# A change to a kernel

A Trainium2 kernel in Tile. Each change is traced through the code before it is run; then its result is given, and at the end why.

## The inputs

From the reference program:

~~~python
D_MODEL = 1024
BATCH = 1
SEQ = 1024
DEPTH = 1
DEC_BATCH = 8
DEC_SEQ = 16
PAST_LEN = 512
CHUNK = 64
EPS = 1e-6
LRU_WIDTH = D_MODEL // 2
LRU_BLOCKS = 8
LRU_BLOCK_W = LRU_WIDTH // LRU_BLOCKS
CONV_W = 4
LRU_C = 8.0
N_HEADS = 8
N_KV_HEADS = 2
HEAD_DIM = 64
ATTN_WIDTH = N_HEADS * HEAD_DIM
N_IDX_HEADS = 8
IDX_DIM = 64
TOPK_MAX = 256
Q_BLOCK = 128
ROPE_THETA = 10000.0
D_FF = ((8 * D_MODEL // 3 + 255) // 256) * 256
PROJ_SIZES = (LRU_WIDTH, LRU_WIDTH, N_HEADS * HEAD_DIM, N_KV_HEADS * HEAD_DIM,
              N_KV_HEADS * HEAD_DIM, N_IDX_HEADS * IDX_DIM, IDX_DIM, N_IDX_HEADS)
D_IN = sum(PROJ_SIZES)
kernel_name = "hymba_rglru_dsa_streaming_step"
_drawn_inputs = setup_inputs
def setup_inputs(seed: int = 0) -> dict:
    key = jax.random.key(seed)
    ks = jax.random.split(key, 24)
    f32 = jnp.float32
    nrm = lambda kk, shape, s: jax.random.normal(kk, shape, f32) * s
    a8 = jax.random.uniform(ks[10], (LRU_WIDTH,), f32, 0.9, 0.999)
    a_base = a8 ** (1.0 / LRU_C)
    return {
        "x_prompt": nrm(ks[0], (BATCH, SEQ, D_MODEL), 1.0),
        "x_sample": nrm(ks[1], (DEC_BATCH, DEC_SEQ, D_MODEL), 1.0),
        "cache_k": nrm(ks[2], (DEC_BATCH, PAST_LEN, N_KV_HEADS, HEAD_DIM), 1.0),
        "cache_v": nrm(ks[3], (DEC_BATCH, PAST_LEN, N_KV_HEADS, HEAD_DIM), 1.0),
        "cache_kidx": nrm(ks[4], (DEC_BATCH, PAST_LEN, IDX_DIM), 1.0),
        "state_h": nrm(ks[5], (DEC_BATCH, LRU_WIDTH), 0.5),
        "state_conv": nrm(ks[6], (DEC_BATCH, CONV_W - 1, LRU_WIDTH), 1.0),
        "norm_mix": 1.0 + nrm(ks[7], (D_MODEL,), 0.01),
        "w_in": nrm(ks[8], (D_MODEL, D_IN), D_MODEL ** -0.5),
        "conv_w": nrm(ks[9], (CONV_W, LRU_WIDTH), CONV_W ** -0.5),
        "conv_b": nrm(ks[11], (LRU_WIDTH,), 0.01),
        "w_rg": nrm(ks[12], (LRU_BLOCKS, LRU_BLOCK_W, LRU_BLOCK_W), LRU_BLOCK_W ** -0.5),
        "b_rg": nrm(ks[13], (LRU_BLOCKS, LRU_BLOCK_W), 0.01),
        "w_ig": nrm(ks[14], (LRU_BLOCKS, LRU_BLOCK_W, LRU_BLOCK_W), LRU_BLOCK_W ** -0.5),
        "b_ig": nrm(ks[15], (LRU_BLOCKS, LRU_BLOCK_W), 0.01),
        "lru_lambda": jnp.log(a_base) - jnp.log1p(-a_base),
        "q_norm": 1.0 + nrm(ks[16], (HEAD_DIM,), 0.01),
        "k_norm": 1.0 + nrm(ks[17], (HEAD_DIM,), 0.01),
        "w_out": nrm(ks[18], (LRU_WIDTH + ATTN_WIDTH, D_MODEL), (LRU_WIDTH + ATTN_WIDTH) ** -0.5),
        "norm_ffn": 1.0 + nrm(ks[19], (D_MODEL,), 0.01),
        "w_ffn_in": nrm(ks[20], (D_MODEL, 2 * D_FF), D_MODEL ** -0.5),
        "w_ffn_out": nrm(ks[21], (D_FF, D_MODEL), D_FF ** -0.5),
    }
def setup_inputs(seed=0):
    import zlib
    import numpy as np
    out = dict(_drawn_inputs(seed))
    spreads = {}
    factors = {'norm_mix': 4.606,
     'b_rg': 34.59,
     'b_ig': 28.382,
     'q_norm': 8.0,
     'k_norm': 5.671,
     'norm_ffn': 31.77,
     'conv_b': 3.801}
    for name, (base, spread) in spreads.items():
        noise = np.random.default_rng([zlib.crc32(name.encode()), seed]).standard_normal(out[name].shape)
        drawn = base * np.exp(spread * noise) if base else spread * noise
        out[name] = __import__('jax').numpy.asarray(drawn.astype(out[name].dtype))
    for name, factor in factors.items():
        out[name] = (out[name] * factor).astype(out[name].dtype)
    return out
~~~

## The kernel

This version passes the check below. Parts that the changes do not touch are left out, as marked.

~~~python
from contextlib import ExitStack
import numpy as np
import concourse.bass as bass
import concourse.tile as tile
from concourse import mybir
from concourse._compat import with_exitstack
F32 = mybir.dt.float32
F32R = mybir.dt.float32r
BF16 = mybir.dt.bfloat16
I32 = mybir.dt.int32
AF = mybir.ActivationFunctionType
ALU = mybir.AluOpType
AX = mybir.AxisListType
PSUM = bass.MemoryType.PSUM
D = 1024
ND = 8
NT = 9
NP = 8
DFF = 2816
NF = DFF // 128
LW = 512
EPS = 1e-6
BIG = float(2.0 ** 100)
LOW = -3.0e38
PAST = 512
NB = 8
TS = 16
KS = PAST + TS
class Kernel:
    def __init__(self, ctx, tc, I, O):
        self.ctx, self.tc, self.I, self.O = ctx, tc, I, O
        self.nc = tc.nc
        self.pe = 0.0
        self.clock = 0.0
    def run(self, streams, width, side=(), carry=(), drain=True):
        todo = list(streams)[::-1]
        act = list(carry)
# ... lines 38 to 68 left out
    def mm(self, out, lhsT, rhs, start, stop):
        n = 1
        for v in rhs.shape[1:]:
            n *= v
        self.pe += max(n, 256 if lhsT.shape[-1] > 64 else 128) / 2400.0
        self.nc.tensor.matmul(out, lhsT, rhs, start=start, stop=stop)
    def tr(self, out, in_):
        self.pe += 0.109
        n = in_.shape[0]
        self.nc.tensor.transpose(out, in_, self.ident[0:n, 0:n])
    def ps(self, n=512, name="ps"):
        return self.psum.tile([128, 512], F32, tag="b", name=name)
    def hi(self, out, in_, eng="act"):
        nc = self.nc
        if eng == "act":
            nc.scalar.activation(out, in_, AF.Copy)
        elif eng == "pool":
            nc.gpsimd.tensor_scalar(out, in_, 1.0, 0.0, op0=ALU.mult, op1=ALU.add)
        else:
            nc.vector.tensor_copy(out, in_)
    def lo(self, out, in_, hi, eng="dve"):
        e = self.nc.vector if eng == "dve" else self.nc.gpsimd
        e.tensor_tensor(out, in_, hi.bitcast(F32), op=ALU.subtract)
    def split(self, out, in_, he="act", le="dve"):
        self.hi(out[:, 0], in_, he)
        self.lo(out[:, 1], in_, out[:, 0], le)
    def mm3(self, out, lh, ll, rh, rl, start, stop):
        self.mm(out, ll, rh, start, False)
        self.mm(out, lh, rl, False, False)
        self.mm(out, lh, rh, False, stop)
    def newton_rsqrt(self, out, v, pool, w):
        nc = self.nc
        r = pool.tile([128, w], F32, tag="nr0", name="nr0")
        t = pool.tile([128, w], F32, tag="nr1", name="nr1")
        nc.scalar.activation(r, v, AF.Sqrt)
        nc.vector.reciprocal(r, r)
        nc.vector.tensor_tensor(t, r, r, op=ALU.mult)
        nc.vector.tensor_tensor(t, t, v, op=ALU.mult)
        nc.vector.tensor_scalar(t, t, -0.5, 1.5, op0=ALU.mult, op1=ALU.add)
        nc.vector.tensor_tensor(out, r, t, op=ALU.mult)
    def build(self, upto=99):
        ctx, tc, nc, I, O = self.ctx, self.tc, self.nc, self.I, self.O
        L = "left"
        R = "right"
        self.psum = ctx.enter_context(tc.tile_pool(name="psum", bufs=8, space=PSUM))
        self.const = ctx.enter_context(tc.tile_pool(name="const", bufs=1, side=L))
        self.dram = ctx.enter_context(tc.tile_pool(name="dram", bufs=1, space=bass.MemoryType.DRAM))
        right, yst, mid, hst, kist = (ExitStack() for _ in range(5))
        pool = lambda st, name, side, bufs=1: st.enter_context(tc.tile_pool(name=name, bufs=bufs, side=side))
        self.raw = pool(right, "raw", R, 2)
        self.wr = pool(right, "wr", R, 8)
# ... lines 120 to 124 left out
        self.vhl = vk_p.tile([128, NT, 2, 128], F32R, name="vhl")
        self.kn = vk_p.tile([128, NT, 128], F32, name="kn")
        self.kss = vk_p.tile([128, NT, 2], F32, name="kss")
        self.wi = vk_p.tile([128, NT, 8], F32, name="wi")
        self.yF = yF_p.tile([128, 4, 1152], F32, name="yF")
        self.ki1 = ki_p.tile([128, 1152], F32R, name="ki1")
        self.ki2 = ki_p.tile([128, 1152], F32R, name="ki2")
        self.h = [h_p.tile([128, ND, 2, 384], F32R, tag="h", name=f"h{t}") for t in range(3)]
        def close():
            for st in (kist, hst, mid, yst, right):
                st.close()
        wqi = []
        with tc.tile_pool(name="t1a", bufs=2, side=R) as tp:
            g, wk = self.load_kv_weights(tp)
            self.run([self.norm_kv(i, tp, g, wk) for i in range(NT)], 3, [self.load_512(1792, wqi)])
        s_p = pool(mid, "s", R)
        self.tk_p = pool(mid, "tk", R)
        self.s = {i: s_p.tile([128, KS if i == NP else 128 * (i + 1)], F32, name=f"s{i}") for i in range(2, NT)}
        groups = [self.tk_group(n, t, a) for n, (t, a) in enumerate(self.TK)]
        self.jk = [self.tk_p.tile([128, 1024], BF16, name=f"jk{a}") for a in range(2)]
        self.scored, self.masked, self.tk_done = set(), {0, 1}, set()
        self.qst = {}
        self.m_free, self.m_turn, self.m_next, self.m_extra = self.M_BUFS, 0, 0, None
        side = [self.topk(g, p) for g, p in zip(groups, self.TK_PACE)]
        with tc.tile_pool(name="q12", bufs=1, side=R) as q12:
            q1s = q12.tile([128, NB, 8, TS], F32R, name="q1s")
            q2s = q12.tile([64, NB, 8, TS], F32R, name="q2s")
            with tc.tile_pool(name="t1b", bufs=2, side=R) as tp:
                side = self.run([self.index(i, tp, wqi, q1s, q2s) for i in self.INDEX_ORDER], 3, side)
            with tc.tile_pool(name="si", bufs=2, side=R) as tp:
# ... lines 155 to 160 left out
        if upto < 2:
            return close()
        with tc.tile_pool(name="lru", bufs=1, side=R) as tp:
            side = self.run(self.lru(tp), 2, side)
# ... lines 165 to 168 left out
        self.qn = q_p.tile([128, NT, 512], F32, name="qn")
        with tc.tile_pool(name="tq", bufs=2, side=R) as tp:
            side = self.run(self.q_proj(tp), 3, side)
        hst.close()
        acc_p = ctx.enter_context(tc.tile_pool(name="acc", bufs=1, side=L))
        self.acc = [acc_p.tile([128, D], F32, name=f"acc{i}") for i in range(NT)]
        k_p = pool(mid, "kst", R)
        self.k1 = k_p.tile([128, 2, 1024], F32R, name="k1")
        self.k2 = k_p.tile([128, 2, 1024], F32R, name="k2")
        self.ksT = k_p.tile([128, 2, 128], F32R, name="ksT")
        with tc.tile_pool(name="woa", bufs=2, side=L) as tp:
            w = self.load_wout([[(0, c * 128, 128)] for c in range(4)])
            side = self.run([self.out_tile(i, w, tp, True) for i in range(NT)], 2, side + [self.k_rope(tp)])
        if upto < 4:
            return close()
        wb = []
        with tc.tile_pool(name="att", bufs=2, side=R) as tp:
            self.m_extra = 0
            self.mask01 = tp.tile([128, 256], F32, name="mask01", bufs=1)
            nc.gpsimd.memset(self.mask01, 0.0)
            nc.gpsimd.memset(self.mask01[0:64, 192:256], -BIG)
            att = lambda order: [self.attn(i, kv, tp) for i in order for kv in range(2)]
            with tc.tile_pool(name="smp", bufs=2, side=L) as sp:
                x = self.sample_prep(sp)
                side, carry = self.run([self.sample_attn(b, sp, *x) for b in range(NB)] + att(self.ATT_FIRST), 2, side,
                                       drain=False)
            self.run(att(self.ATT_REST), 2, side + [self.load_wb(wb)], carry)
        mid.close()
        if upto < 5:
            return close()
        hf_p = ctx.enter_context(tc.tile_pool(name="hf", bufs=3, side=L))
        self.hf = [hf_p.tile([128, ND, 2, 384], F32R, tag="hf", name=f"hf{t}") for t in range(3)]
        self.fw = ctx.enter_context(tc.tile_pool(name="fw", bufs=2, side=L))
        with tc.tile_pool(name="wob", bufs=2, side=L) as tp:
            self.gf = tp.tile([128, D], F32, name="gffn", bufs=1)
            nc.sync.dma_start(self.gf, I["norm_ffn"][None, :].to_broadcast([128, D]))
            self.run([self.out_tile(i, wb, tp, False) for i in range(NT)], 3)
        yst.close()
        if upto < 6:
            return close()
        with tc.tile_pool(name="ffn", bufs=2, side=R) as tp:
            self.ffn(tp)
        close()
    INDEX_ORDER = (2, 3, 4, 5, 6, 7, 8)
    M_BUFS = 8
    ATT_FIRST = (0, 1)
    ATT_REST = (2, 3, 4, 5, 6, 7)
    def consts(self):
        nc, I, c = self.nc, self.I, self.const
        self.ident = c.tile([128, 128], F32, name="ident")
        nc.sync.dma_start(self.ident, I["ident"])
    def wload(self, src_ap, shape, eng=None):
        t = self.raw.tile([128] + shape, F32, tag="raw", name="raw")
        (eng or self.nc.sync).dma_start(t, src_ap)
        return t
    def wslot(self, shape):
        return self.wr.tile([128] + shape, F32R, tag="w", name="w")
    def norm_T(self, x, xs, g, hT, off, tp):
        nc = self.nc
        ss = tp.tile([128, 2], F32, tag="ss", name="ss", bufs=4)
        sq = xs if xs is not x else tp.tile([128, D], BF16, tag="sqj", name="sqj", bufs=1)
        nc.scalar.activation(sq, x, AF.Square, accum_out=ss[:, 0:1])
        nc.vector.tensor_scalar(ss[:, 0:1], ss[:, 0:1], 1.0 / D, EPS, op0=ALU.mult, op1=ALU.add)
        self.newton_rsqrt(ss[:, 1:2], ss[:, 0:1], tp, 1)
        nc.vector.scalar_tensor_tensor(xs, x, ss[:, 1:2], g, op0=ALU.mult, op1=ALU.mult)
        yield 4.5
        for q in range(2):
            pt = self.ps()
            for j in range(4):
                d = 4 * q + j
                self.tr(pt[:, j * 128:(j + 1) * 128], xs[:, d * 128:(d + 1) * 128])
            p3 = pt.rearrange("p (a t) -> p a t", a=4)
            hi = hT[:, 4 * q:4 * q + 4, 0, off:off + 128]
            nc.scalar.activation(hi, p3, AF.Copy)
            nc.vector.tensor_tensor(hT[:, 4 * q:4 * q + 4, 1, off:off + 128], p3, hi.bitcast(F32), op=ALU.subtract)
    def tables(self, pool, i):
        t = pool.tile([128, 2, 64], F32, tag="tab", name="tab", bufs=2)
        self.nc.sync.dma_start(t, self.I["rope"][i].rearrange("p (a d) -> p a d", a=2))
        return t
    def rope(self, out, x, tab, H, pool, e1="dve", e2="pool", e3="dve", x1=None, bufs=2):
        nc = self.nc
        E = {"dve": nc.vector, "pool": nc.gpsimd}
        t2 = pool.tile([128, H, 64], F32, tag="rp", name="rp", bufs=bufs)
        E[e1].tensor_tensor(out, x if x1 is None else x1, tab[:, None, 0, :].to_broadcast([128, H, 64]), op=ALU.mult)
        for a, b in ((0, 32), (32, 0)):
            E[e2].tensor_tensor(t2[:, :, a:a + 32], x[:, :, b:b + 32],
                                tab[:, None, 1, a:a + 32].to_broadcast([128, H, 32]), op=ALU.mult)
        E[e3].tensor_tensor(out, out, t2, op=ALU.add)
    def h_lhs(self, i, d, x):
        return self.h[i // 3][:, d, x, (i % 3) * 128:(i % 3) * 128 + 128]
    def load_kv_weights(self, tp):
        nc, I = self.nc, self.I
        g = tp.tile([128, D], F32, name="gmix", bufs=1)
        self.x0 = tp.tile([128, D], F32, tag="x", name="x", bufs=4)
        nc.sync.dma_start(self.x0, self.x_src(0))
        nc.sync.dma_start(g, I["norm_mix"][None, :].to_broadcast([128, D]))
        wk = tp.tile([128, ND, 2, 328], F32R, name="wk", bufs=1)
        w_in = I["w_in"].rearrange("(d p) n -> p d n", p=128)
        for q in range(4):
            t = self.raw.tile([128, 2, 328], F32, tag="raw", name="raw")
# ... lines 269 to 273 left out
    def norm_kv(self, i, tp, g, wk):
        nc, I, O = self.nc, self.I, self.O
        if i:
            x = tp.tile([128, D], F32, tag="x", name="x", bufs=4)
# ... lines 278 to 286 left out
        kv = tp.tile([128, 328], F32, tag="kv", name="kv")
        nc.scalar.activation(kv, pk[:, :328], AF.Copy)
        tab = self.tables(tp, i)
        kr = tp.tile([128, 64], F32, tag="kr", name="kr")
        self.rope(kr[:, None, :], kv[:, None, 256:320], tab, 1, tp, "dve", "pool", "dve")
        nc.gpsimd.tensor_scalar(self.kn[:, i, :], kv[:, 0:128], 1.0, 0.0, op0=ALU.mult, op1=ALU.add)
        sq = tp.tile([128, 128], F32, tag="sq", name="sq")
# ... lines 294 to 306 left out
    def stack_keys(self, src, k1, k2):
        nc = self.nc
        pt = self.ps()
        self.tr(pt[0:64, 0:128], src)
        p = pt[0:64, 0:128]
        nc.scalar.activation(k1[0:64], p, AF.Copy)
        nc.scalar.activation(k2[64:128], p, AF.Copy)
        nc.vector.tensor_tensor(k1[64:128], p, k1[0:64].bitcast(F32), op=ALU.subtract)
        nc.vector.tensor_tensor(k2[0:64], p, k1[0:64].bitcast(F32), op=ALU.subtract)
    def load_512(self, c0, out):
        w_in = self.I["w_in"].rearrange("(d p) n -> p d n", p=128)
        for q in range(4):
            t = self.wload(w_in[:, 2 * q:2 * q + 2, c0:c0 + 512], [2, 512])
            for o in range(2):
                w = self.wslot([2, 512])
                self.split(w, t[:, o, :])
                out.append(w)
                yield 2.0
    def index(self, i, tp, w, q1s, q2s):
# ... lines 326 to 333 left out
        qs = tp.tile([128, 8, 64], F32, tag="qs", name="qs", bufs=1)
        qr = tp.tile([128, 8, 64], F32, tag="qr", name="qr")
        nc.scalar.activation(qs, p3, AF.Copy)
        self.rope(qr, qs, tab, 8, tp, x1=p3, bufs=1)
        yield 3.5
        if i == NP:
            for half in range(2):
# ... lines 341 to 348 left out
                nc.vector.tensor_tensor(q1s[0:64, :, hs, :].rearrange("p b h t -> p h b t"), p,
                                        qh.bitcast(F32), op=ALU.subtract)
            return
        qe, qo = self.stack_queries(qr.rearrange("p h d -> p (h d)"), 4, tp)
        yield 2.0
        W = 128 * (i + 1)
# ... lines 355 to 357 left out
        for hh in range(8):
            for c in range(nch):
# ... lines 360 to 363 left out
                r = tp.tile([128, 512], F32, tag="relu", name="relu", bufs=3)
# ... lines 365 to 372 left out
    def stack_queries(self, src, npair, tp, tag="qeo"):
# ... lines 374 to 378 left out
        qeo = tp.tile([128, 2, n], F32R, tag=tag, name="qeo")
# ... lines 380 to 385 left out
    def qk(self, out, qe, qo, j, k1, k2):
        mm = self.mm
        sl = slice((j // 2) * 128, (j // 2) * 128 + 128)
        if j % 2 == 0:
            mm(out, qe[:, sl], k1, True, False)
            mm(out, qe[64:128, sl], k2[64:128], False, True)
        else:
            mm(out, qo[:, sl], k2, True, False)
            mm(out, qo[0:64, sl], k1[0:64], False, True)
    def sample_sel(self, tp):
        nc = self.nc
        self.e16 = tp.tile([128, TS], F32, name="e16", bufs=1)
        nc.vector.tensor_reduce(self.e16, self.ident.rearrange("p (h q) -> p q h", h=8), axis=AX.X, op=ALU.add)
        self.wiT = tp.tile([128, NB], F32, name="wiT", bufs=1)
        wd = self.dram.tile([NB, TS, 8], F32, name="wd")
        nc.sync.dma_start(wd.rearrange("b q h -> (b q) h"), self.wi[:, NP, :])
        for h in range(8):
            nc.sync.dma_start(self.wiT[h * TS:(h + 1) * TS, :], wd[:, :, h].rearrange("b q -> q b"))
        return [self.ps(), self.ps()]
    def sample_index(self, b, tp, q1s, q2s, acc):
        nc, I = self.nc, self.I
        H = KS // 2
        ck = tp.tile([128, 4, 64], F32, tag="ck", name="ck", bufs=3)
        nc.sync.dma_start(ck, I["cache_kidx"][b].rearrange("(a p) d -> p a d", p=128))
        sel = tp.tile([128, 2, 128], F32R, tag="sel", name="sel")
        nc.gpsimd.memset(sel.bitcast(F32), 0.0)
        wsel = tp.tile([128, TS], F32, tag="wsel", name="wsel")
# ... lines 413 to 419 left out
        kb = tp.tile([128, KS], F32R, tag="kb", name="kb")
        nc.scalar.activation(kb[0:64, :PAST], pt[0:64, :], AF.Copy)
        nc.vector.tensor_tensor(kb[64:128, :PAST], pt[0:64, :], kb[0:64, :PAST].bitcast(F32), op=ALU.subtract)
        new = slice(1024 + TS * b, 1024 + TS * b + TS)
        nc.gpsimd.tensor_scalar(kb[:, PAST:], self.ki1[:, new].bitcast(F32), 1.0, 0.0, op0=ALU.mult, op1=ALU.add)
        yield 2.0
        rs = []
        for c in range(2):
            sl = slice(c * H, (c + 1) * H)
            pc = self.ps()
            o = pc[:, :H]
            self.mm(o, q1s[:, b].rearrange("p h t -> p (h t)"), kb[:, sl], True, False)
            self.mm(o, q2s[:, b].rearrange("p h t -> p (h t)"), kb[0:64, sl], False, True)
            r = tp.tile([128, 2, H], F32R, tag="sr", name="sr", bufs=3)
            nc.scalar.activation(r[:, 0], o, AF.Relu)
            nc.vector.scalar_tensor_tensor(r[:, 1], o, 0.0, r[:, 0].bitcast(F32), op0=ALU.max, op1=ALU.subtract)
            rs.append(r)
        yield 1.5
        for c in range(2):
            self.mm3(acc[c][:, :H], sel[:, 0], sel[:, 1], rs[c][:, 0], rs[c][:, 1], b == 0, b == NB - 1)
    TK = (((2, 3, 4), True), ((8,), False), ((5, 6), True), ((7,), False))
    TK_PACE = (5.0, 2.0, 8.0, 6.0)
    TK_AFTER = (None, None, 0, 1)
    def tk_group(self, n, tiles, act):
        nc, tp = self.nc, self.tk_p
        g = dict(tiles=tiles, act=act, n=len(tiles), id=n)
        for dt, names in ((I32, ("cand", "cx", "d")), (F32, ("cnt", "kk", "v", "c", "t"))):
            a = tp.tile([128, len(names), len(tiles)], dt, name=f"tk{n}_{names[0]}")
            for x, nm in enumerate(names):
                g[nm] = a[:, x]
        for j, i in enumerate(tiles):
            k, w = (132, KS) if i == NP else (256, 128 * (i + 1))
            nc.gpsimd.memset(g["kk"][:, j:j + 1], float(2 * k - 1 - w if act else k))
        nc.gpsimd.memset(g["cand"], 0)
        if act:
            nc.vector.tensor_scalar(g["cand"], g["cand"], -2 ** 31, None, op0=ALU.bitwise_xor)
        return g
    def topk(self, g, pace):
        nc = self.nc
        cand = g["cand"]
        after = self.TK_AFTER[g["id"]]
        while not self.scored.issuperset(g["tiles"]) or (after is not None and after not in self.tk_done):
            yield 1.0
        for b in range(31, -1, -1):
            if 0 < b < 31:
                nc.vector.tensor_scalar(g["cx"], cand, 1 << (b - 1), None, op0=ALU.bitwise_xor)
            for j, i in enumerate(g["tiles"]):
                s = self.s[i]
                w = s.shape[1]
                t = cand.bitcast(F32)[:, j:j + 1]
                if g["act"]:
                    nc.scalar.activation(self.jk[1][:, :w], s, AF.Sign, bias=t, accum_out=g["cnt"][:, j:j + 1])
                else:
                    nc.vector.tensor_scalar(self.jk[0][:, :w], s, t, None, op0=ALU.is_ge, op1=ALU.add,
                                            accum_out=g["cnt"][:, j:j + 1])
            nc.vector.scalar_tensor_tensor(g["d"], g["cnt"], 0.0, g["kk"], op0=ALU.add, op1=ALU.is_lt)
            if b == 31:
                nc.vector.tensor_scalar(g["d"], g["d"], 31, 31, op0=ALU.logical_shift_left,
                                        op1=ALU.arith_shift_right)
                nc.vector.scalar_tensor_tensor(cand, g["d"], 1 << 30, cand, op0=ALU.bitwise_xor, op1=ALU.bitwise_xor)
            else:
                nc.vector.scalar_tensor_tensor(cand, g["d"], b, g["cx"] if b else cand,
                                               op0=ALU.logical_shift_left, op1=ALU.bitwise_xor)
            yield pace
        self.tk_done.add(g["id"])
        self.topk_threshold(g)
        yield pace
        for j in range(g["n"]):
            if self.m_extra is not None:
                while not self.m_free:
                    yield 0.5
                self.m_free -= 1
                self.m_extra += 1
            self.topk_mask(g, j)
            self.masked.add(g["tiles"][j])
            yield pace
    def topk_threshold(self, g):
        nc = self.nc
        v, c, t, T = g["v"], g["c"], g["t"], g["cand"].bitcast(F32)
        if not g["act"]:
            nc.vector.tensor_copy(v, T)
            return
        nc.vector.tensor_scalar(v, T, -1.0, None, op0=ALU.mult)
        for j, i in enumerate(g["tiles"]):
            w = self.s[i].shape[1]
            nc.vector.tensor_scalar(self.jk[0][:, :w], self.s[i], v[:, j:j + 1], None, op0=ALU.is_gt, op1=ALU.add,
                                    accum_out=c[:, j:j + 1])
        nc.vector.tensor_scalar(c, c, 256.0, 2.0 ** -24 * (1 + 2.0 ** -20), op0=ALU.is_ge, op1=ALU.mult)
        nc.vector.scalar_tensor_tensor(t, v, -1.0, v, op0=ALU.mult, op1=ALU.max)
        nc.vector.tensor_tensor(t, t, c, op=ALU.mult)
        nc.vector.tensor_tensor(v, v, t, op=ALU.add)
        nc.vector.scalar_tensor_tensor(t, v, -1.0, v, op0=ALU.mult, op1=ALU.max)
        nc.vector.tensor_scalar(t, t, 1.1754944e-38, None, op0=ALU.is_gt)
        nc.vector.tensor_tensor(v, v, t, op=ALU.mult)
    def topk_mask(self, g, j):
        nc = self.nc
        i = g["tiles"][j]
        s = self.s[i]
        w = s.shape[1]
        k = 132 if i == NP else 256
        v, c = g["v"][:, j:j + 1], g["c"][:, j:j + 1]
        eq = self.jk[0]
        rk = (self.raw.tile([128, 1024], F32, tag="raw", name="rk") if self.m_extra is None
              else self.wr.tile([128, 1024], F32, tag="w", name="rk"))
        nc.vector.tensor_scalar(eq[:, :w], s, v, BIG, op0=ALU.is_equal, op1=ALU.mult)
        nc.vector.tensor_tensor_scan(rk[:, :w], eq[:, :w], eq[:, :w], 0.0, op0=ALU.add, op1=ALU.max)
        nc.vector.tensor_scalar(s, s, v, None, op0=ALU.is_gt, op1=ALU.add, accum_out=c)
        nc.vector.tensor_scalar(c, c, -BIG, k * BIG, op0=ALU.mult, op1=ALU.add)
        nc.vector.scalar_tensor_tensor(eq[:, :w], rk[:, :w], c, eq[:, :w], op0=ALU.is_le, op1=ALU.mult)
        nc.gpsimd.tensor_scalar(s, s, BIG, -BIG, op0=ALU.mult, op1=ALU.add)
        nc.gpsimd.tensor_tensor(s, s, eq[:, :w], op=ALU.add)
    def load_cols128(self, src, c0, he="act", le="dve", pool=None):
        t = self.wload(src.rearrange("(d p) n -> p d n", p=128)[:, :, c0:c0 + 128], [ND, 128])
        out = []
        for q in range(2):
            w = (pool or self.wr).tile([128, 4, 2, 128], F32R, tag="w", name="w")
            self.hi(w[:, :, 0, :], t[:, 4 * q:4 * q + 4, :], he)
            self.lo(w[:, :, 1, :], t[:, 4 * q:4 * q + 4, :], w[:, :, 0, :], le)
            out.append(w)
        return out
    def proj_T(self, out, w, h):
        for d in range(ND):
            ww = w[d // 4]
            self.mm3(out, ww[:, d % 4, 0, :], ww[:, d % 4, 1, :], h[:, d, 0, :], h[:, d, 1, :],
                     d == 0, d == ND - 1)
            if d % 2:
                yield 0.0
    def lru(self, lp):
        nc, I, O = self.nc, self.I, self.O
        V, S = nc.vector, nc.scalar
        pr = self.raw.tile([40, LW], F32, tag="raw", name="pr")
# ... lines 551 to 560 left out
        prm = lp.tile([128, 4, 40], F32, name="prm")
        V.tensor_copy(prm, pt[:, :160].rearrange("p (c n) -> p c n", c=4))
        hb = lp.tile([128, 4, 2], F32, name="hb")
        V.tensor_scalar(hb, prm[:, :, 6:8], 0.5, None, op0=ALU.mult)
        lam = prm[:, :, 5]
        e, z, sv, p = (lp.tile([128, 4], F32, name=n) for n in ("sp_e", "sp_z", "sp_s", "sp_p"))
        V.tensor_scalar(e, lam, -1.0, None, op0=ALU.mult)
        V.tensor_tensor(e, e, lam, op=ALU.min)
        S.activation(e, e, AF.Exp)
        V.tensor_scalar(sv, e, 2.0, None, op0=ALU.add)
        V.reciprocal(sv, sv)
        V.tensor_tensor(sv, sv, e, op=ALU.mult)
        V.tensor_tensor(z, sv, sv, op=ALU.mult)
# ... lines 574 to 577 left out
        V.tensor_tensor(p, p, sv, op=ALU.mult)
        V.tensor_scalar(e, lam, -1.0, 0.0, op0=ALU.mult, op1=ALU.max)
        V.scalar_tensor_tensor(p, p, 2.0, e, op0=ALU.mult, op1=ALU.add)
        sp2 = lp.tile([128, 4], F32, name="sp2")
        m4 = lp.tile([128, 4], F32, name="m4")
        V.tensor_scalar(sp2, p, 2.0, None, op0=ALU.mult)
        V.tensor_scalar(m4, p, -4.0, None, op0=ALU.mult)
        self.prm, self.hb, self.sp2, self.m4 = prm, hb, sp2, m4
        self.tail = lp.tile([128, 4, 36], F32, name="tail")
        self.wq = {}
        return [f(c, lp) for c in range(4) for f in (self.lru_gate, self.lru_main)]
    def lru_weights(self, n):
        if n < 8 and n not in self.wq:
            c = (512 if n % 2 == 0 else 0) + 128 * (n // 2)
            self.wq[n] = self.load_cols128(self.I["w_in"], c, "act", "pool")
    def lru_gate(self, c, lp):
        self.lru_weights(2 * c)
        self.lru_weights(2 * c + 1)
        y = self.yF[:, c, :]
        for t in range(3):
            pg = self.ps()
            yield from self.proj_T(pg[:, :384], self.wq[2 * c], self.h[t])
            self.nc.scalar.activation(y[:, 384 * t:384 * t + 384], pg[:, :384], AF.Gelu_apprx_tanh)
            yield 0.0
    def lru_main(self, c, lp):
        nc, I = self.nc, self.I
        V, S = nc.vector, nc.scalar
        prm, hb, sp2, m4, tail = self.prm, self.hb, self.sp2, self.m4, self.tail
        self.lru_weights(2 * c + 2)
        C = lambda nm: lp.tile([128, 1152], F32, tag="c", name=nm, bufs=5)
        braw = self.raw.tile([128, 2, 128], F32, tag="raw", name="braw")
# ... lines 609 to 612 left out
        bd = lp.tile([128, 2, 2, 128], F32R, tag="bd", name="bd", bufs=2)
# ... lines 614 to 618 left out
        def conv(t, px):
            sl = slice(384 * t, 384 * t + 384)
            n = 384 if t < 2 else 256
            xp = lp.tile([128, 411], F32, tag="xp", name="xp", bufs=2)
# ... lines 623 to 645 left out
            xh = lp.tile([128, 2, 384], F32R, tag="xh", name="xh", bufs=2)
            self.split(xh, xc[:, sl], "act", "pool")
            xhs.append(xh)
        def gates(t):
            sl = slice(384 * t, 384 * t + 384)
            xh = xhs[t]
            for k, dst in ((0, tr), (1, ti)):
                pg = self.ps()
                self.mm3(pg[:, :384], bd[:, k, 0, :], bd[:, k, 1, :], xh[:, 0], xh[:, 1], True, True)
                S.activation(dst[:, sl], pg[:, :384], AF.Tanh, scale=0.5, bias=hb[:, c, k:k + 1])
            S.activation(tt[:, sl], tr[:, sl], AF.Tanh, scale=sp2[:, c:c + 1], bias=sp2[:, c:c + 1])
            V.scalar_tensor_tensor(ti[:, sl], ti[:, sl], 1.0, xc[:, sl], op0=ALU.add, op1=ALU.mult)
# ... lines 658 to 668 left out
        S.activation(tr, tr, AF.Exp, scale=m4[:, c:c + 1], bias=m4[:, c:c + 1])
        st = C("st")
        S.activation(st, tt, AF.Sqrt, scale=0.25)
        V.scalar_tensor_tensor(tt, tr, 1.0, tt, op0=ALU.add, op1=ALU.mult)
        V.scalar_tensor_tensor(st, tr, 1.0, st, op0=ALU.add, op1=ALU.mult)
# ... lines 674 to 683 left out
        V.tensor_tensor(y, y, tr, op=ALU.mult)
    def lru_out(self, lp):
        nc, O = self.nc, self.O
        pt = self.ps()
        for c in range(4):
            self.tr(pt[0:36, c * 128:(c + 1) * 128], self.tail[:, c, :])
        to = self.raw.tile([36, LW], F32, tag="raw", name="to")
        nc.vector.tensor_copy(to, pt[0:36, :])
        nc.sync.dma_start(O["conv_p"][0], to[0:3])
        nc.sync.dma_start(O["conv_s"].rearrange("b j f -> (b j) f"), to[3:27])
        nc.sync.dma_start(O["h_p"], to[27:28])
        nc.sync.dma_start(O["h_s"], to[28:36])
    def fold(self, pool, tab, g):
        t = pool.tile([128, 2, 64], F32, tag="tabg", name="tabg")
        M = self.nc.gpsimd.tensor_tensor
        M(t[:, 0, :], tab[:, 0, :], g, op=ALU.mult)
        M(t[:, 1, 0:32], tab[:, 1, 0:32], g[:, 32:64], op=ALU.mult)
        M(t[:, 1, 32:64], tab[:, 1, 32:64], g[:, 0:32], op=ALU.mult)
        return t
    def load_cols256(self, c0, out):
        w_in = self.I["w_in"].rearrange("(d p) n -> p d n", p=128)
        for q in range(2):
            t = self.wload(w_in[:, 4 * q:4 * q + 4, c0:c0 + 256], [4, 256])
            for o in range(2):
                w = self.wslot([2, 2, 256])
                self.hi(w[:, :, 0, :], t[:, 2 * o:2 * o + 2, :], "act")
                self.lo(w[:, :, 1, :], t[:, 2 * o:2 * o + 2, :], w[:, :, 0, :])
                out.append(w)
    def q_proj(self, tp):
        gq = tp.tile([128, 64], F32, name="gq", bufs=1)
        self.nc.sync.dma_start(gq, self.I["q_norm"][None, :].to_broadcast([128, 64]))
        qss = tp.tile([128, NT, 8], F32, name="qss", bufs=1)
        w = [[], []]
        self.load_cols256(1024, w[0])
        self.load_cols256(1280, w[1])
        return [self.q_tile(i, half, w[half], tp, gq, qss) for half in range(2) for i in range(NT)]
    def q_tile(self, i, half, w, tp, gq, qss):
# ... lines 721 to 727 left out
        sq = tp.tile([128, 4, 64], F32, tag="sq", name="sq")
# ... lines 729 to 731 left out
        if half:
            v = qss[:, i, :]
            nc.vector.tensor_scalar(v, v, 1.0 / 64, EPS, op0=ALU.mult, op1=ALU.add)
            rs = tp.tile([128, 8], F32, tag="rs", name="rs")
# ... lines 736 to 738 left out
            o = tp.tile([128, 8, 64], F32, tag="qo", name="qo")
            self.rope(o, x, tab, 8, tp)
            nc.gpsimd.tensor_tensor(x, o, rs[:, :, None].to_broadcast([128, 8, 64]), op=ALU.mult)
    def k_rope(self, tp):
        nc, I, O = self.nc, self.I, self.O
        gk = tp.tile([128, 64], F32, name="gk", bufs=1)
# ... lines 745 to 747 left out
        rs = tp.tile([128, NT, 2], F32, name="krs", bufs=1)
        self.newton_rsqrt(rs.rearrange("p i a -> p (i a)"), v, tp, 2 * NT)
        yield 0.5
        for i in range(NT):
            tab = self.fold(tp, self.tables(tp, i), gk)
            o = tp.tile([128, 2, 64], F32, tag="ko", name="ko")
# ... lines 754 to 775 left out
    def load_wout(self, rows, out=None, lat=None):
        out = [] if out is None else out
        for parts in rows:
            t = self.raw.tile([128, D], F32, tag="raw", name="raw")
# ... lines 780 to 788 left out
    def load_wb(self, out):
        while self.m_turn < 2 * NP:
            yield 1.0
        for j in range(4):
            while self.m_free < 2:
                yield 0.5
            self.m_free -= 2
            self.load_wout([[(0, 512 + 64 * j, 64), (64, 768 + 64 * j, 64)]], out)
            yield 1.0
    def x_src(self, i):
        return (self.I["x_prompt"][0, i * 128:(i + 1) * 128, :] if i < NP
                else self.I["x_sample"].rearrange("b t d -> (b t) d"))
    def out_tile(self, i, w, tp, first):
# ... lines 802 to 804 left out
        ys = tp.tile([128, 2, 4, 128], F32R, tag="ys", name="ys")
# ... lines 806 to 816 left out
        if not first:
            yield 1.0
            xs = tp.tile([128, D], F32, tag="xs", name="xs", bufs=3)
            yield from self.norm_T(self.acc[i], xs, self.gf, self.hf[i // 3], (i % 3) * 128, tp)
    def attn(self, i, kv, tp):
        nc = self.nc
        W = 128 * (i + 1)
        nch = 1 if W <= 512 else 2
        n = W // nch
        mask = self.mask01[:, 256 - W:] if i < 2 else self.s[i]
        while i not in self.masked or (kv and i not in self.qst):
            yield 0.5
        if kv == 0:
            self.qst[i] = self.stack_queries(self.qn[:, i, :], 4, self.raw, "raw")
            yield 2.0
        qe, qo = self.qst[i]
        pb = []
        turn = self.m_next
        self.m_next += 1
        for j in range(4):
            h = 4 * kv + j
            while not self.m_free or self.m_turn != turn:
                yield 0.5
            self.m_free -= 1
            m = self.wr.tile([128, 1024], F32, tag="w", name="m")
            mx = tp.tile([128, 4], F32, tag="mx", name="mx", bufs=6)
            for c in range(nch):
                sl = slice(c * n, (c + 1) * n)
                pc = self.ps()
                self.qk(pc[:, :n], qe, qo, h, self.k1[:, kv, sl], self.k2[:, kv, sl])
                nc.vector.tensor_tensor_reduce(m[:, sl], pc[:, :n], mask[:, sl], 1.0, LOW, ALU.add, ALU.max,
                                               mx[:, c:c + 1])
            if nch == 1:
                nc.vector.tensor_scalar(mx[:, 2:3], mx[:, 0:1], -0.125, None, op0=ALU.mult)
            else:
                nc.vector.tensor_scalar(mx[:, 2:3], mx[:, 0:1], mx[:, 1:2], -0.125, op0=ALU.max, op1=ALU.mult)
            nc.scalar.activation(m[:, :W], m[:, :W], AF.Exp, scale=0.125, bias=mx[:, 2:3], accum_out=mx[:, 3:4])
            nc.vector.reciprocal(mx[:, 3:4], mx[:, 3:4])
            nc.gpsimd.tensor_scalar(m[:, :W], m[:, :W], mx[:, 3:4], 0.0, op0=ALU.mult, op1=ALU.add)
            pb.append(m)
            self.m_turn += j == 3
            yield W * 0.00125 if j < 3 else W * 0.0033 + 1.0
        po = self.ps()
        pTs = {}
        def flip(kt):
            pt = self.ps()
            for j in range(4):
                self.tr(pt[:, j * 128:(j + 1) * 128], pb[j][:, kt * 128:(kt + 1) * 128])
            pTs[kt] = tp.tile([128, 2, 512], F32R, tag="pT", name="pT", bufs=2)
            self.split(pTs[kt], pt)
        for kt in range(i + 2):
            if kt <= i:
                flip(kt)
                if kt == i:
                    self.m_free += 4 + self.m_extra
                    self.m_extra = 0
                yield 0.0 if kt else 1.2
            if kt:
                pT = pTs.pop(kt - 1)
                self.mm3(po, self.vhl[:, kt - 1, 0, :], self.vhl[:, kt - 1, 1, :], pT[:, 0], pT[:, 1],
                         kt == 1, kt == i + 1)
                yield 0.3
        a = slice(64 * kv, 64 * kv + 64)
        nc.scalar.activation(self.yF[a, :, i * 128:(i + 1) * 128], po[a].rearrange("p (j t) -> p j t", j=4), AF.Copy)
    def sample_prep(self, tp):
        nc = self.nc
        bd = tp.tile([128, 2, NB, 8, TS], F32R, name="sbd", bufs=1)
# ... lines 884 to 886 left out
        qc = tp.tile([128, 4, 2, 64], F32, name="qc", bufs=1)
# ... lines 888 to 897 left out
        rep = tp.tile([128, NB, 8, TS], BF16, name="rep", bufs=1)
        nc.vector.tensor_copy(rep, self.ident.rearrange("p (b q) -> p b q", b=NB)[:, :, None, :].to_broadcast([128, NB, 8, TS]))
        mb = tp.tile([128, KS], BF16, name="smb", bufs=1)
        return bd, rep, mb
    def sample_attn(self, b, tp, bd, rep, mb):
        nc, I = self.nc, self.I
        H = KS // 2
        while NP not in self.masked:
# ... lines 906 to 908 left out
        ck = tp.tile([128, 4, 128], F32, tag="ck", name="ck", bufs=1)
        nc.sync.dma_start(ck, I["cache_k"][b].rearrange("(a p) k d -> p a (k d)", p=128))
        cv = tp.tile([128, 4, 128], F32, tag="cv", name="cv", bufs=1)
        nc.sync.dma_start(cv, I["cache_v"][b].rearrange("(a p) k d -> p a (k d)", p=128))
        vh = self.wr.tile([128, 2, 4, 128], F32R, tag="w", name="vh")
# ... lines 914 to 917 left out
        kT = tp.tile([128, 2, KS], F32R, tag="kT", name="kT", bufs=2)
# ... lines 919 to 922 left out
        m = tp.tile([128, PAST + 128], F32, tag="sm", name="sm")
        nc.gpsimd.memset(m[:, PAST:], 0.0)
        own = slice(PAST + b * TS, PAST + (b + 1) * TS)
        mx = tp.tile([128, 6], F32, tag="smx", name="smx")
# ... lines 927 to 944 left out
        pT = [self.wr.tile([128, 2, 512], F32R, tag="w", name="spT"),
              tp.tile([128, 2, 128], F32R, tag="spN", name="spN", bufs=1)]
# ... lines 947 to 963 left out
    def ffn(self, fp):
        nc, I, O = self.nc, self.I, self.O
        acts, w1, w2s = {}, {}, {}
        G = 2
        def weights(f):
            if f >= NF:
                return
            w1[f] = [self.load_cols128(I["w_ffn_in"], k * DFF + f * 128, pool=self.wr if (2 * f + k) % 5 else self.fw)
                     for k in range(2)]
            r = self.wload(I["w_ffn_out"][f * 128:(f + 1) * 128, :], [D])
            w2s[f] = []
            for q in range(2):
                w = fp.tile([128, 2, 512], F32R, tag="w2", name="w2", bufs=5)
                self.split(w, r[:, q * 512:(q + 1) * 512])
                w2s[f].append(w)
        def ffn1(f):
            wg, wu = w1.pop(f)
            for t in range(3):
# ... lines 982 to 986 left out
                sg = fp.tile([128, 384], F32, tag="sg", name="sg", bufs=2)
                nc.scalar.activation(sg, pg[:, :384], AF.Silu)
                nc.vector.tensor_tensor(sg, pu[:, :384], sg, op=ALU.mult)
                a = fp.tile([128, 2, 384], F32R, tag="a", name="a", bufs=9)
# ... lines 991 to 1019 left out
_INS = ["x_prompt", "x_sample", "cache_k", "cache_v", "cache_kidx", "state_h", "state_conv", "norm_mix", "w_in",
        "conv_w", "conv_b", "w_rg", "b_rg", "w_ig", "b_ig", "lru_lambda", "q_norm", "k_norm", "w_out", "norm_ffn",
        "w_ffn_in", "w_ffn_out"]
_OUTS = {"yp": (1, 1024, 1024), "ys": (8, 16, 1024), "k_p": (1, 1024, 2, 64), "v_p": (1, 1024, 2, 64),
         "ki_p": (1, 1024, 64), "h_p": (1, 512), "conv_p": (1, 3, 512), "k_s": (8, 16, 2, 64),
         "v_s": (8, 16, 2, 64), "ki_s": (8, 16, 64), "h_s": (8, 512), "conv_s": (8, 3, 512)}
def _constants():
    half = 32
    inv = (10000.0 ** (-np.arange(half) / half)).astype(np.float32)
    pos = np.concatenate([np.arange(1024), np.tile(512 + np.arange(16), 8)]).astype(np.float32)
    ang = (pos[:, None] * inv[None, :]).astype(np.float64)
    c, s = np.cos(ang), np.sin(ang)
    rope = np.concatenate([c, c, -s, s], axis=1).astype(np.float32).reshape(NT, 128, 128)
    return {"ident": np.eye(128, dtype=np.float32), "rope": rope}
@with_exitstack
def hymba_step(ctx, tc, I, O):
    Kernel(ctx, tc, I, O).build()
def kernel(**inputs):
# ... lines 1038 to 1043 left out
    for name, a in given.items():
        arrays[f"in_{name}_dram"] = a
        I[name] = nc.dram_tensor(f"in_{name}_dram", a.shape, mybir.dt.from_np(a.dtype), kind="ExternalInput").ap()
    for i, (name, shape) in enumerate(_OUTS.items()):
        O[name] = nc.dram_tensor(f"out_{i}_dram", shape, F32, kind="ExternalOutput").ap()
# ... lines 1049 to 1053 left out
~~~

## The check

Each version is built for the chip and then run in the instruction-level simulator with its race detector on. The run must end, and the outputs must be finite and agree with the reference within bounds. A version can fail by a data race, a semaphore race, a deadlock, NaN or inf, wrong values, a read of memory that it has not written, or a refusal by the build. The simulator fills memory that was never written with NaN and refuses most reads of bytes that still belong to an earlier tile. Tile gives a tile its slot at its first write; tiles of one tag take their slots in the order in which the code first writes them, while other ready work may be reordered; a deadlock over slots is found when the kernel is built.

## Change 1, to the kernel above

~~~diff
--- before.py
+++ after.py
@@ -8,6 +8,7 @@
 F32R = mybir.dt.float32r
 BF16 = mybir.dt.bfloat16
 I32 = mybir.dt.int32
+I16 = mybir.dt.int16
 AF = mybir.ActivationFunctionType
 ALU = mybir.AluOpType
 AX = mybir.AxisListType
@@ -140,11 +141,11 @@
         s_p = pool(mid, "s", R)
         self.tk_p = pool(mid, "tk", R)
         self.s = {i: s_p.tile([128, KS if i == NP else 128 * (i + 1)], F32, name=f"s{i}") for i in range(2, NT)}
-        groups = [self.tk_group(n, t, a) for n, (t, a) in enumerate(self.TK)]
-        self.jk = [self.tk_p.tile([128, 1024], BF16, name=f"jk{a}") for a in range(2)]
+        groups = self.groups = [self.tk_group(n, t, a) for n, (t, a) in enumerate(self.TK)]
+        self.jk = [self.tk_p.tile([128, 1024], BF16, name=f"jk{a}") for a in range(1 + any(a for _, a in self.TK))]
         self.scored, self.masked, self.tk_done = set(), {0, 1}, set()
         self.qst = {}
-        self.m_free, self.m_turn, self.m_next, self.m_extra = self.M_BUFS, 0, 0, None
+        self.m_free, self.m_turn, self.m_next, self.in_att = self.M_BUFS, 0, 0, False
         side = [self.topk(g, p) for g, p in zip(groups, self.TK_PACE)]
         with tc.tile_pool(name="q12", bufs=1, side=R) as q12:
             q1s = q12.tile([128, NB, 8, TS], F32R, name="q1s")
@@ -183,8 +184,8 @@
             return close()
         wb = []
         with tc.tile_pool(name="att", bufs=2, side=R) as tp:
-            self.m_extra = 0
-            self.mask01 = tp.tile([128, 256], F32, name="mask01", bufs=1)
+            self.in_att = True
+            self.mask01 = self.kn[:, 0:2, :].rearrange("p i d -> p (i d)")
             nc.gpsimd.memset(self.mask01, 0.0)
             nc.gpsimd.memset(self.mask01[0:64, 192:256], -BIG)
             att = lambda order: [self.attn(i, kv, tp) for i in order for kv in range(2)]
@@ -221,6 +222,9 @@
         t = self.raw.tile([128] + shape, F32, tag="raw", name="raw")
         (eng or self.nc.sync).dma_start(t, src_ap)
         return t
+    def scratch(self, name):
+        return (self.wr.tile([128, 1024], F32, tag="w", name=name) if self.in_att
+                else self.raw.tile([128, 1024], F32, tag="raw", name=name))
     def wslot(self, shape):
         return self.wr.tile([128] + shape, F32R, tag="w", name="w")
     def norm_T(self, x, xs, g, hT, off, tp):
@@ -331,7 +335,7 @@
                 yield 0.0
         p3 = pq.rearrange("p (h d) -> p h d", h=8)
         tab = self.tables(tp, i)
-        qs = tp.tile([128, 8, 64], F32, tag="qs", name="qs", bufs=1)
+        qs = self.yF[:, i % 2, 0:512].rearrange("p (h d) -> p h d", h=8)
         qr = tp.tile([128, 8, 64], F32, tag="qr", name="qr")
         nc.scalar.activation(qs, p3, AF.Copy)
         self.rope(qr, qs, tab, 8, tp, x1=p3, bufs=1)
@@ -437,13 +441,13 @@
         yield 1.5
         for c in range(2):
             self.mm3(acc[c][:, :H], sel[:, 0], sel[:, 1], rs[c][:, 0], rs[c][:, 1], b == 0, b == NB - 1)
-    TK = (((2, 3, 4), True), ((8,), False), ((5, 6), True), ((7,), False))
-    TK_PACE = (5.0, 2.0, 8.0, 6.0)
-    TK_AFTER = (None, None, 0, 1)
+    TK = (((2, 3, 4), False), ((7, 8), False), ((5, 6), False))
+    TK_PACE = (2.0, 2.0, 2.0)
+    TK_AFTER = (None, 0, 1)
     def tk_group(self, n, tiles, act):
         nc, tp = self.nc, self.tk_p
         g = dict(tiles=tiles, act=act, n=len(tiles), id=n)
-        for dt, names in ((I32, ("cand", "cx", "d")), (F32, ("cnt", "kk", "v", "c", "t"))):
+        for dt, names in ((I32, ("cand", "cx", "d", "e")), (F32, ("cnt", "kk", "v", "c", "t"))):
             a = tp.tile([128, len(names), len(tiles)], dt, name=f"tk{n}_{names[0]}")
             for x, nm in enumerate(names):
                 g[nm] = a[:, x]
@@ -451,6 +455,7 @@
             k, w = (132, KS) if i == NP else (256, 128 * (i + 1))
             nc.gpsimd.memset(g["kk"][:, j:j + 1], float(2 * k - 1 - w if act else k))
         nc.gpsimd.memset(g["cand"], 0)
+        nc.gpsimd.memset(g["t"], 0.0)
         if act:
             nc.vector.tensor_scalar(g["cand"], g["cand"], -2 ** 31, None, op0=ALU.bitwise_xor)
         return g
@@ -460,44 +465,91 @@
         after = self.TK_AFTER[g["id"]]
         while not self.scored.issuperset(g["tiles"]) or (after is not None and after not in self.tk_done):
             yield 1.0
-        for b in range(31, -1, -1):
-            if 0 < b < 31:
+        if not g["act"]:
+            g["key"] = self.tk_p.tile([128, max(sum(self.s[i].shape[1] for i in h["tiles"]) for h in self.groups)], BF16,
+                                      tag="key", name="key", bufs=1)
+            o = 0
+            g["keys"] = []
+            for i in g["tiles"]:
+                w = self.s[i].shape[1]
+                a = g["key"][:, o:o + w]
+                nc.vector.tensor_copy(a, self.s[i].bitcast(BF16).rearrange("p (n x) -> p n x", x=2)[:, :, 1])
+                g["keys"].append(a)
+                o += w
+            yield pace
+        last = 0 if g["act"] else 16
+        for b in range(31, last - 1, -1):
+            if last < b < 31:
                 nc.vector.tensor_scalar(g["cx"], cand, 1 << (b - 1), None, op0=ALU.bitwise_xor)
-            for j, i in enumerate(g["tiles"]):
-                s = self.s[i]
-                w = s.shape[1]
-                t = cand.bitcast(F32)[:, j:j + 1]
-                if g["act"]:
-                    nc.scalar.activation(self.jk[1][:, :w], s, AF.Sign, bias=t, accum_out=g["cnt"][:, j:j + 1])
-                else:
-                    nc.vector.tensor_scalar(self.jk[0][:, :w], s, t, None, op0=ALU.is_ge, op1=ALU.add,
-                                            accum_out=g["cnt"][:, j:j + 1])
+            self.topk_count(g, cand.bitcast(F32))
             nc.vector.scalar_tensor_tensor(g["d"], g["cnt"], 0.0, g["kk"], op0=ALU.add, op1=ALU.is_lt)
             if b == 31:
                 nc.vector.tensor_scalar(g["d"], g["d"], 31, 31, op0=ALU.logical_shift_left,
                                         op1=ALU.arith_shift_right)
                 nc.vector.scalar_tensor_tensor(cand, g["d"], 1 << 30, cand, op0=ALU.bitwise_xor, op1=ALU.bitwise_xor)
             else:
-                nc.vector.scalar_tensor_tensor(cand, g["d"], b, g["cx"] if b else cand,
+                nc.vector.scalar_tensor_tensor(cand, g["d"], b, g["cx"] if b > last else cand,
                                                op0=ALU.logical_shift_left, op1=ALU.bitwise_xor)
             yield pace
+        if not g["act"]:
+            yield from self.topk_lower(g)
+            t, cx = g["t"], g["cx"].bitcast(F32)
+            d = g["d"].bitcast(F32)
+            for b in range(15, -1, -1):
+                if b:
+                    nc.vector.tensor_scalar(cx, t, float(1 << (b - 1)), None, op0=ALU.add)
+                self.topk_count(g, t)
+                nc.vector.scalar_tensor_tensor(d, g["cnt"], 0.0, g["kk"], op0=ALU.add, op1=ALU.is_lt)
+                nc.vector.scalar_tensor_tensor(t, d, -float(1 << b), cx if b else t, op0=ALU.mult, op1=ALU.add)
+                yield pace
         self.tk_done.add(g["id"])
         self.topk_threshold(g)
         yield pace
         for j in range(g["n"]):
-            if self.m_extra is not None:
-                while not self.m_free:
-                    yield 0.5
-                self.m_free -= 1
-                self.m_extra += 1
+            while self.in_att and not self.m_free:
+                yield 0.5
             self.topk_mask(g, j)
             self.masked.add(g["tiles"][j])
             yield pace
+    def topk_count(self, g, t):
+        nc = self.nc
+        for j, i in enumerate(g["tiles"]):
+            w = self.s[i].shape[1]
+            if g["act"]:
+                nc.scalar.activation(self.jk[1][:, :w], self.s[i], AF.Sign, bias=t[:, j:j + 1],
+                                     accum_out=g["cnt"][:, j:j + 1])
+            else:
+                nc.vector.tensor_scalar(self.jk[0][:, :w], g["keys"][j], t[:, j:j + 1], None, op0=ALU.is_ge,
+                                        op1=ALU.add, accum_out=g["cnt"][:, j:j + 1])
+    def topk_lower(self, g):
+        nc = self.nc
+        V = nc.vector
+        T, E, S, c, v = g["cand"], g["e"], g["d"], g["c"], g["v"]
+        V.tensor_scalar(T, T, -65536, None, op0=ALU.bitwise_and)
+        V.tensor_scalar(E, T, 0x7F800000, None, op0=ALU.bitwise_and)
+        V.tensor_scalar(E.bitcast(F32), E.bitcast(F32), 2.0 ** -126, None, op0=ALU.max)
+        V.tensor_scalar(S, E, 0x7F800000, None, op0=ALU.bitwise_xor)
+        T, S = T.bitcast(F32), S.bitcast(F32)
+        V.scalar_tensor_tensor(c, T, 2.0 ** 22, S, op0=ALU.mult, op1=ALU.mult)
+        V.tensor_scalar(v, T, 0.0, -65535.0, op0=ALU.is_lt, op1=ALU.mult)
+        V.scalar_tensor_tensor(c, v, 32768.0, c, op0=ALU.add, op1=ALU.add)
+        for j, i in enumerate(g["tiles"]):
+            s = self.s[i]
+            w = s.shape[1]
+            while self.in_att and not self.m_free:
+                yield 0.5
+            x = self.scratch("x16")
+            V.tensor_scalar(x[:, :w], s, 2.0 ** 22, S[:, j:j + 1], op0=ALU.mult, op1=ALU.mult)
+            V.tensor_scalar(x[:, :w], x[:, :w], c[:, j:j + 1], 32767.0, op0=ALU.subtract, op1=ALU.min)
+            g["keys"][j] = g["keys"][j].bitcast(I16)
+            V.tensor_scalar(g["keys"][j], x[:, :w], -32768.0, None, op0=ALU.max)
+            yield 1.5
     def topk_threshold(self, g):
         nc = self.nc
         v, c, t, T = g["v"], g["c"], g["t"], g["cand"].bitcast(F32)
         if not g["act"]:
-            nc.vector.tensor_copy(v, T)
+            nc.vector.scalar_tensor_tensor(v, t, 0.0, c, op0=ALU.add, op1=ALU.add)
+            nc.vector.scalar_tensor_tensor(v, v, 2.0 ** -23, g["e"].bitcast(F32), op0=ALU.mult, op1=ALU.mult)
             return
         nc.vector.tensor_scalar(v, T, -1.0, None, op0=ALU.mult)
         for j, i in enumerate(g["tiles"]):
@@ -519,8 +571,7 @@
         k = 132 if i == NP else 256
         v, c = g["v"][:, j:j + 1], g["c"][:, j:j + 1]
         eq = self.jk[0]
-        rk = (self.raw.tile([128, 1024], F32, tag="raw", name="rk") if self.m_extra is None
-              else self.wr.tile([128, 1024], F32, tag="w", name="rk"))
+        rk = self.scratch("rk")
         nc.vector.tensor_scalar(eq[:, :w], s, v, BIG, op0=ALU.is_equal, op1=ALU.mult)
         nc.vector.tensor_tensor_scan(rk[:, :w], eq[:, :w], eq[:, :w], 0.0, op0=ALU.add, op1=ALU.max)
         nc.vector.tensor_scalar(s, s, v, None, op0=ALU.is_gt, op1=ALU.add, accum_out=c)
@@ -868,8 +919,7 @@
             if kt <= i:
                 flip(kt)
                 if kt == i:
-                    self.m_free += 4 + self.m_extra
-                    self.m_extra = 0
+                    self.m_free += 4
                 yield 0.0 if kt else 1.2
             if kt:
                 pT = pTs.pop(kt - 1)
~~~

### Trace

1. The diff in order.
 - `I16` is added.
 - `self.groups` is kept, and `jk` has one tile when no group is `act`. `m_extra` becomes `in_att`.
 - `mask01` moves into `kn[:, 0:2, :]`.
 - `scratch` picks tag `w` of `wr` or tag `raw` of `raw`.
 - `qs` moves into `yF[:, i % 2, 0:512]`.
 - `TK` has three groups, all on VectorE. `e` is added and `t` is cleared.
 - `topk` searches bits 31..16 on BF16 keys (tag `key`, bufs=1), then 16 bits on int16 keys built by `topk_lower`.
 - `topk_threshold` rebuilds `v` from `t`, `c` and `e`.
 - `rk` uses `scratch`, and `attn` returns 4 to `m_free`.

2. Space. Key widths are 384+512+640=1536, 1024+528=1552 and 768+896=1664, so `key` takes 3328 bytes. One `jk` (2048 bytes) goes. Net growth is near 1.3 KiB in `tk`, while `mask01` (1 KiB) and `qs` (2 KiB) leave their phases. No total can be formed from the printed lines; growth is small. `tk_p.tile` is called while later pools are open, but `wr` likewise gets its first tile inside `t1a`, in `load_512`.

3. Upper search: does a truncated key give the same count? For a positive candidate the low half is 0, so s >= t exactly when hi(s) >= hi(t). On the negative side b=31 gives 0 xor -1 xor 2^30 = 0xBFFFFFFF, whose low half is all ones. Then hi(s)0000 <= hi(t)FFFF in magnitude exactly when hi(s) <= hi(t). Both agree with the full compare. At b=17, `last < b` gives `cx = cand ^ 1<<16`; at b=16 the update uses `cand`. All 16 upper bits are decided, the last without toggling bit 15.

4. `topk_lower` by numbers. `T & -65536` clears the low half. With exponent e, E = 2^(e-127) and S = 2^(128-e), so S·E = 2 and T·2^22·S is the 24-bit significand as an integer. Positive T: c = T_int + 32768, so offsets 0..65535 map to -32768..32767. Negative T is the top of its bin: v = -65535, c = T_int - 32767, so s from T_int-65535 to T_int maps to the same range. All magnitudes stay below 2^24, exact in fp32. A neighbour across a binade gives -32768.5 or 32767.5, clipped before int16 conversion, so no rounding of a fraction arises.

5. Do clipped values spoil counts? Values above the bin join 32767, and every tested t is at most 32767, so they stay counted. Values below join -32768, which is reached only without being tested. Trips: b=15 tests 0 and moves to 16384 or -16384; a middle trip b=8 adds 128, or 128-256; b=0 keeps t or subtracts 1. Ends are 32767 and -32768. The `t` memset of 0.0 in `tk_group` supplies the first read.

6. Reconstruction: `(t + 0 + c) * 2^-23 * E` gives (T_int+offset)·2^-23·E, which is s bit for bit. Hence `is_equal` in `topk_mask` finds the kth value. `c` is overwritten by its accumulator only after the threshold. `S` lives in `d` across the yields of `topk_lower`, and each group has its own `d`; it becomes the comparison flag only afterwards.

7. Zero threshold: E is raised to 2^-126 and S = 2^127. Then `x = s * 2^22 * S` overflows to ±inf for ordinary s. The next instruction computes inf - 32768, min 32767, and then max -32768, giving the proper end values. s = 0 gives 0, with no 0·inf since S is finite. T = -0 cannot be chosen, as -0 counts as >= 0. So `x` may hold inf in scratch, though nothing non-finite reaches the keys. Masked entries may also overflow; the fill is in omitted lines. Whether a scratch inf is reported is not shown. This stays a real risk, not a proven failure.

8. Operands. An immediate with one [P,1] pointer is a form `mx[:, 1:2], -0.125` already employs. The Trainium skill (DVE: scalar operands) says elements are converted to fp32 on load, so int16 against an fp32 scalar is exact. `accum_out` is fp32. The keys are in SBUF at 2-byte-aligned starts; reading the upper half at byte 2 is element aligned, as the SBUF page requires.

9. Key slot. Group 1 waits for 0 in `tk_done`, and group 2 waits for 1. `tk_done.add` follows the last `topk_count`, and threshold and mask never read keys. Thus the next `key` is traced after all readers of the old one. Within a group, the I16 write follows the BF16 reads on overlapping bytes, a dependency Tile orders.

10. `qs` in `yF`: the activation writes it and `rope` reads it with no yield between. Tile i+2 reuses the half after i's readers are traced. `lru_gate` fills `yF` only after the index phase. Uses in omitted index lines cannot be judged. 2048 bytes fit in a row of 1152 floats.

11. `mask01`: 2·128 = 256 contiguous floats, cleared fully and then set in part. W=128 takes columns 128..255 and W=256 takes all. Could a later reader want old `kn[:, 0:2]`? `k_rope` was started in the preceding phase and attention needs its `k1`; earlier reads precede the memset as tracked accesses. Readers in omitted `sample_prep` lines are unseen.

12. Slots. In attention, `scratch` runs only with `m_free >= 1`, so at most 7 accounted `w` tiles are held. x16 and rk have all readers traced before the next yield, so the slot frees through VectorE work already traced; omitting the decrement strands nothing. A wait for `m_free` cannot hold up its own supplier: `attn` waits for `masked` before taking any m. Turns are assigned after that wait. After `m_turn` reaches 16, `load_wb` may consume all eight, when masks are done. Before attention x16 takes one of two raw slots for one step, as rk did. The omitted `sample_attn` accounting is not judged.

13. Progress: tiles 2..4 precede 7, 8, then 5, 6. `sample_attn` needs 8, and `ATT_REST` meets 5 after group 2, which no attention tile blocks.

14. Weighing. The arithmetic is exact and no certain fault appears. The riskiest new access is the overflowing `x[:, :w]`, closed in value by `op1=ALU.min` with 32767.0 and the following `ALU.max`. What remains is an inf report on scratch, or an effect in omitted lines. The forecast is a pass.

Verdict before the run: it passes the check (chance of passing: 73 in 100).

### Result

The version produced NaN or inf.

~~~text
NonfiniteError: x16_1863 has 4096 nonfinite elements, 8.333333333333332%
~~~

## Trying a fix

Step 7 foresaw it: `x16` overflows before its clip. The 8.33% belongs to 49152 = 128·384 values, tile 2; the 4096 are likely its masked 64·64 block, whose fill overflows. `s` must be bounded before scaling, on both sides because of the zero threshold.

~~~diff
--- before.py
+++ after.py
@@ -534,4 +534,7 @@
         V.tensor_scalar(v, T, 0.0, -65535.0, op0=ALU.is_lt, op1=ALU.mult)
         V.scalar_tensor_tensor(c, v, 32768.0, c, op0=ALU.add, op1=ALU.add)
+        lim = g["cnt"]
+        V.tensor_scalar(lim, E.bitcast(F32), 4.0, None, op0=ALU.mult)
+        V.tensor_scalar(v, E.bitcast(F32), -4.0, None, op0=ALU.mult)
         for j, i in enumerate(g["tiles"]):
             s = self.s[i]
@@ -540,5 +543,6 @@
                 yield 0.5
             x = self.scratch("x16")
-            V.tensor_scalar(x[:, :w], s, 2.0 ** 22, S[:, j:j + 1], op0=ALU.mult, op1=ALU.mult)
+            V.tensor_scalar(x[:, :w], s, v[:, j:j + 1], lim[:, j:j + 1], op0=ALU.max, op1=ALU.min)
+            V.tensor_scalar(x[:, :w], x[:, :w], 2.0 ** 22, S[:, j:j + 1], op0=ALU.mult, op1=ALU.mult)
             V.tensor_scalar(x[:, :w], x[:, :w], c[:, j:j + 1], 32767.0, op0=ALU.subtract, op1=ALU.min)
             g["keys"][j] = g["keys"][j].bitcast(I16)
~~~

Values in the bin stay below 2E in magnitude, so bounds of ±4E leave them alone. Scaled, the bounds are ±2^25, beyond every bin, so outsiders still reach the int16 ends, also at a zero threshold. `cnt` and `v` are free until the lower search and the threshold, and no space is added. Two pointer scalars in one instruction are new here, both fp32. A later fault in the int16 search or the moved tiles could still show. Chance of passing: 83 in 100.

The patched version passed the check.

The run confirms that bounding `s` before scaling cures the fault for the check; the patched version was not run on a chip. The int16 search, the three VectorE groups and the moved tiles all stay. It costs one more VectorE instruction per score tile and two more per group. The run does not show what the masked fill is, nor whether any row has a zero threshold, so the need for the upper bound rests on arithmetic. In the printed lines two pointer scalars in one instruction are new only for VectorE: the ScalarE `AF.Tanh` with `scale=sp2[:, c:c + 1], bias=sp2[:, c:c + 1]` already takes two.

## Why change 1 failed

The rule that decides is that a stored intermediate that a later VectorE instruction reads as float, as it does `x` here, has to be finite under this check, whatever that instruction makes of it. The fill is written in omitted lines. With `LOW`, -3.0e38·2^22 already overflows; with `-BIG`, the product overflows only where S reaches 2^6. If the 4096 elements are the masked 64·64 block, all 64 of its rows overflow, which makes a fill near `LOW` likely. Before the change, `s` was compared with the candidate directly and no scaled copy of it was stored.

By the code's arithmetic, -inf becomes -32768, the intended key; the checker objects to the inf in `x`. No chip was run.

On a chip. Only the checker objects to this; by the code and the pages no harm to the result on a chip follows (not run).

The trace in hindsight. Step 7 found that `x = s * 2^22 * S` can overflow and wrote "Masked entries may also overflow", then left it as "Whether a scratch inf is reported is not shown". The check's failure list names NaN or inf apart from wrong values and does not limit it to the outputs, so an infinite intermediate in SBUF should have been weighed as a failure in itself. Step 14 then treated `ALU.min` and `ALU.max` as closing it "in value", which answers only whether the keys are right.

Step 7 also spent its numbers on a zero threshold. With the printed `LOW = -3.0e38` or `BIG = float(2.0 ** 100)` as a candidate fill, the result of the first scaling instruction should have been computed: the former overflows for every threshold, the latter once E is 2^-5 or less.

To carry over. When a change scales values before clipping them, compute each stored intermediate for the extremes, a mask fill included, as well as for ordinary values. Under a check that rejects inf on the way, a later clip does not save an overflow already written.
